# A change to a kernel

A Trainium2 kernel in Tile for eight cores. Each change is traced through the code before it is run; then its result is given, and at the end why.

## The inputs

From the reference program:

~~~python
D_MODEL = 1024
BATCH = 1
SEQ = 512
DEPTH = 1
GRID_W = 64
CTX_LEN = 256
RET_HEADS = 4
RET_QK_DIM = 256
RET_V_DIM = 512
RET_CHUNK = 128
CONV_DIM = D_MODEL
CONV_WIDTH = 31
D_FF = 2816
ROPE_BASE = 10000.0
EPS = 1e-6
N_MOD = 9
RET_QK_W = RET_HEADS * RET_QK_DIM
RET_V_W = RET_HEADS * RET_V_DIM
K0 = RET_QK_W
V0 = 2 * RET_QK_W
G0 = V0 + RET_V_W
C0 = G0 + RET_V_W
GA0 = C0 + 2 * CONV_DIM
GB0 = GA0 + D_MODEL
IN_WIDTH = GB0 + D_MODEL
IN_SPLITS = (K0, V0, G0, C0, GA0, GB0)
kernel_name = 'hybrid_retention_conformer_dit'
F32 = jnp.float32
_first_inputs = setup_float32
_narrow_inputs = setup_float32
~~~

The reference program's inputs, by name, type and shape, before any split over the cores:

~~~text
x: bfloat16 [1, 512, 1024]
c: bfloat16 [1, 1024]
ctx: bfloat16 [1, 256, 1024]
c_ctx: bfloat16 [1024]
w_mod: bfloat16 [1, 1024, 9216]
b_mod: bfloat16 [1, 9216]
norm_ffn1: bfloat16 [1, 1024]
w_ffn1_in: bfloat16 [1, 1024, 5632]
w_ffn1_out: bfloat16 [1, 2816, 1024]
norm_mix: bfloat16 [1, 1024]
w_in: bfloat16 [1, 1024, 10240]
ret_decay_f: bfloat16 [1, 4]
ret_decay_b: bfloat16 [1, 4]
ret_gn_w: bfloat16 [1, 2048]
w_ret_out: bfloat16 [1, 2048, 1024]
conv_w: bfloat16 [1, 31, 1024]
conv_b: bfloat16 [1, 1024]
conv_ln_w: bfloat16 [1, 1024]
conv_ln_b: bfloat16 [1, 1024]
w_conv_out: bfloat16 [1, 1024, 1024]
w_out: bfloat16 [1, 1024, 1024]
norm_ffn2: bfloat16 [1, 1024]
w_ffn2_in: bfloat16 [1, 1024, 5632]
w_ffn2_out: bfloat16 [1, 2816, 1024]
final_norm: bfloat16 [1024]
~~~

## The kernel

This version passes the check below.

~~~python
import numpy as np
from concourse import mybir
import concourse.bass as bass
BF = mybir.dt.bfloat16
F32 = mybir.dt.float32
ACT = mybir.ActivationFunctionType
OP = mybir.AluOpType
AX = mybir.AxisListType
EPS = 1e-6
G8 = [list(range(8))]
SZ = (128, 128, 96)
LNEXP = "natural_log_exp_and_others"
SILU = "silu_and_others"
CC, CA, CB = 0, 1, 2
def input_shard_spec():
    e = ("core_a", "core_b", "hbm")
    return {
        "c": (None, e), "c_ctx": (e,), "w_mod": (None, e, None), "ctx": (None, e, None),
        "conv_b": (None, e), "conv_ln_w": (None, e), "conv_ln_b": (None, e),
        "ret_gn_w": (None, e), "conv_w": (None, None, e),
        "w_ffn1_out": (None, e, None), "w_ffn2_out": (None, e, None), "w_out": (None, e, None),
        "w_ret_out": (None, None, e), "w_conv_out": (None, None, e),
    }
def kernel(tc, ins, outs):
    nc = tc.nc
    out = outs[0]
    ds = bass.ds
    import ml_dtypes
    bf = ml_dtypes.bfloat16
    inv = 10000.0 ** (-np.arange(0, 128, 2, dtype=np.float64) / 128.0)
    p64 = np.arange(128) % 64
    sgn = np.where(np.arange(128) < 64, -1.0, 1.0)[:, None]
    ar = np.arange(8)[None, :] * inv[p64][:, None]
    ac = np.arange(64)[None, :] * inv[p64][:, None]
    rope = np.concatenate([np.cos(ar), np.cos(ac), sgn * np.sin(ar), sgn * np.sin(ac)], axis=1).astype(np.float32)
    rope_d = nc.inline_tensor(rope, name="rope_tab")
    cst = np.zeros((128, 192), np.float32)
    cst[:, 0:128] = np.eye(128)
    for j in range(2):
        for p in range(128):
            cst[p, 128 + j * 32 + j * 16 + p % 16] = 1.0
    cst_d = nc.inline_tensor(cst.astype(bf), name="cst_tab")
    sel = np.zeros((8, 8, 128), np.float32)
    for r in range(8):
        hh = r // 2
        sel[r, 2 * hh: 2 * hh + 2, :] = 1.0 / 512
    sel_d = nc.inline_tensor(sel.astype(bf), name="sel_tab")
    import contextlib
    st = contextlib.ExitStack()
    with st:
        wp = st.enter_context(tc.sbuf_pool(name="w", bufs=1))
        ap = st.enter_context(tc.sbuf_pool(name="a", bufs=1))
        tp_ = st.enter_context(tc.sbuf_pool(name="tmp", bufs=1))
        pp = st.enter_context(tc.psum_pool(name="ps", bufs=8))
        class TP:
            def tile(self, shape, dt, name, bufs=None):
                if bufs is not None:
                    return tp_.tile(shape, dt, name=name, bufs=bufs)
                if shape[-1] <= 32 and len(shape) == 2:
                    return tp_.tile(shape, dt, name=name, tag="tt", bufs=6)
                if dt == F32:
                    return tp_.tile(shape, dt, name=name, tag="tf", bufs=8)
                return tp_.tile(shape, dt, name=name, tag="tb", bufs=8)
        tp = TP()
        def psum():
            return pp.tile([128, 512], F32, name="ps")
        def psum_bf():
            return pp.tile([128, 1024], BF, name="psb", tag="ps")
        U1 = ap.tile([128, 3, 8, 8, 32], BF, name="U1")
        RX1 = ap.tile([128, 3, 8, 256], BF, name="RX1")
        U2 = ap.tile([128, 3, 8, 8, 32], BF, name="U2")
        WM = ap.tile([128, 8192], BF, name="WM")
        SM = ap.tile([128, 6144], BF, name="SM")
        wm0 = ap.tile([128, 2048], BF, name="wm0")
        MG0 = ap.tile([128, 8, 32], F32, name="MG0")
        MG1 = ap.tile([128, 8, 112], F32, name="MG1")
        wk = wp.tile([128, 8, 256], BF, name="wk")
        wv = wp.tile([128, 8, 256], BF, name="wv")
        def view(t, o, n, f32=False):
            a = t[:]
            if len(a.shape) == 5:
                a = a.rearrange("p a b c d -> p (a b c d)")
            elif len(a.shape) == 4:
                a = a.rearrange("p a b c -> p (a b c)")
            elif len(a.shape) == 3:
                a = a.rearrange("p a b -> p (a b)")
            a = a[:, o:o + n]
            return a.bitcast(F32) if f32 else a
        wm1 = WM[:, 0:7168]
        dtmp = view(WM, 0, 6144, True)
        OG = view(WM, 0, 8192).rearrange("p (r j f) -> p r j f", r=8, j=2)
        YC = view(U1, 0, 4096).rearrange("p (r f) -> p r f", r=8)
        SG = view(U1, 4096, 2048)[0:8].rearrange("p (a f) -> p a f", a=4)
        SL = view(RX1, 0, 2048)[0:8].rearrange("p (a f) -> p a f", a=4)
        RXw = view(RX1, 2048, 4096).rearrange("p (c r f) -> p c r f", c=2, r=8)
        U3 = U2[:, 0:2]
        FO = view(WM, 0, 8192)[0:64].rearrange("p (r d) -> p r d", r=8)
        xc = view(SM, 0, 1024)[0:32]
        xab = view(SM, 1024, 1024)[0:64]
        xn = view(SM, 4352, 1536, True).rearrange("p (c k i) -> p c k i", c=3, k=8)
        m1 = view(SM, 5888, 224, True).rearrange("p (a b) -> p a b", b=2)
        P = view(SM, 0, 3072).rearrange("p (k f) -> p k f", k=6)
        oT = view(SM, 3072, 1024).rearrange("p (j f) -> p j f", j=2)
        rgs = view(SM, 4096, 1024).rearrange("p (j f) -> p j f", j=2)
        yv = view(SM, 5120, 1024, True)
        st.enter_context(tc.manual_schedule())
        ccol = wp.tile([128, 2], BF, name="ccol")
        cstt = wp.tile([128, 192], BF, name="cstt")
        ident = cstt[:, 0:128]
        for i in range(2):
            nc.sync.dma_start(out=wm0[:, i * 1024:(i + 1) * 1024], in_=ins["w_mod"][0, :, i * 1024:(i + 1) * 1024])
        nc.scalar.dma_start(out=ccol[:, 0:1], in_=ins["c"][0, :].rearrange("(a b) -> a b", b=1))
        nc.scalar.dma_start(out=ccol[:, 1:2], in_=ins["c_ctx"][:].rearrange("(a b) -> a b", b=1))
        nc.sync.dma_start(out=xc, in_=ins["ctx"][0])
        nc.scalar.dma_start(out=cstt[:], in_=cst_d[:])
        nc.scalar.preload_act_table_set(SILU)
        def r128(t):
            return t.rearrange("(a b) -> a b", b=128)
        bm = ins["b_mod"][0, :]
        rows0 = wp.tile([24, 128], BF, name="rows0")
        rows1 = wp.tile([108, 128], BF, name="rows1")
        nc.gpsimd.dma_start(out=rows0[0:16, :], in_=r128(bm[0:2048]))
        nc.gpsimd.dma_start(out=rows0[16:24, :], in_=r128(ins["norm_ffn1"][0, :]))
        dec = wp.tile([128, 2, 4], BF, name="dec")
        nc.gpsimd.dma_start(out=dec[:, 0, :], in_=ins["ret_decay_f"][0:1, :].to_broadcast([128, 4]))
        nc.gpsimd.dma_start(out=dec[:, 1, :], in_=ins["ret_decay_b"][0:1, :].to_broadcast([128, 4]))
        pid = nc.partition_id()
        hd = pid // 2
        bulk = []
        def big(eng, out_, in_, depth=2):
            i = eng.dma_start(out=out_, in_=in_)
            if len(bulk) >= depth:
                tc.add_manual_dep(i.ins, bulk[-depth].ins.name, mybir.DependencyInfo(mybir.DependencyClass.Sync, mybir.DependencyReason.DATA), reason="few loads in flight")
            bulk.append(i)
        for t in range(2):
            nc.sync.dma_start(out=xab[t * 32:(t + 1) * 32, :], in_=ins["x"][0, ds(pid * 32 + t * 256, 32), :])
        def load_in(nm):
            w = wp.tile([128, 8, 2, 352], BF, name=nm, tag="ffn_in")
            src = ins[nm][0].rearrange("(k p) f -> p k f", p=128)
            for m in range(2):
                for kh in range(2):
                    big(nc.sync, w[:, kh * 4:kh * 4 + 4, m, :], src[:, kh * 4:kh * 4 + 4, ds(pid * 352 + m * 2816, 352)])
            return w
        def load_out(nm):
            w = wp.tile([128, 3, 1024], BF, name=nm, tag="ffn_out")
            big(nc.sync, w[:, 0:2, :], ins[nm][0, 0:256, :].rearrange("(t p) d -> p t d", p=128))
            nc.sync.dma_start(out=w[0:96, 2, :], in_=ins[nm][0, 256:352, :])
            return w
        w1i = load_in("w_ffn1_in")
        cc_ctx = tc.collective(replica_groups=G8, sems=29, shared_outs=[MG0[:], MG1[:], U1[:], RX1[:], U2[:], WM[:], wk[:], wv[:]])
        cc = cc_ctx.__enter__()
        semi = [0]
        def bcast(dst, src, pat, **kw):
            s = cc.sems[semi[0]]
            semi[0] += 1
            cc.remote_dma_broadcast_einops(dst, src, remote_sem=s, **{("rearrange" if "S" in pat.split("->")[0] else "repeat"): pat}, **kw)
            cc.wait_inc(s, 16, acquire=[dst])
        AG = "R p f -> S p R f"
        w1o = load_out("w_ffn1_out")
        for i in range(4):
            big(nc.sync, wm1[:, i * 1792:(i + 1) * 1792], ins["w_mod"][0, :, 2048 + i * 1792:2048 + (i + 1) * 1792])
        win = ins["w_in"][0].rearrange("(k p) f -> p k f", p=128)
        def load_win(nm, off, n, w=None):
            w = w or wp.tile([128, 8, n], BF, name=nm)
            big(nc.sync, w[:], win[:, :, ds(off, n)])
            return w
        load_win("wk", hd * 256 + 1024, 256, wk)
        load_win("wv", pid * 256 + 2048, 256, wv)
        wq = load_win("wq", hd * 256, 256)
        wca = load_win("wca", pid * 128 + 6144, 128)
        wcg = load_win("wcg", pid * 128 + 7168, 128)
        wrg = load_win("wrg", pid * 256 + 4096, 256)
        wga = load_win("wga", pid * 128 + 8192, 128)
        wgb = load_win("wgb", pid * 128 + 9216, 128)
        wro = wp.tile([128, 16, 128], BF, name="wro")
        big(nc.sync, wro[:], ins["w_ret_out"][0].rearrange("(k p) f -> p k f", p=128))
        wco = wp.tile([128, 8, 128], BF, name="wco")
        big(nc.sync, wco[:], ins["w_conv_out"][0].rearrange("(k p) f -> p k f", p=128))
        wo = wp.tile([128, 1024], BF, name="wo")
        big(nc.sync, wo[:], ins["w_out"][0])
        epsb = wp.tile([128, 1], F32, name="epsb")
        nc.vector.memset(epsb[:], EPS)
        lnq = wp.tile([128, 1], F32, name="lnq")
        nc.vector.memset(lnq[:], float(np.log(1.0 / 16)))
        ones1 = wp.tile([128, 1], BF, name="ones1")
        nc.vector.memset(ones1[:], 1.0)
        onesm = wp.tile([128, 128], BF, name="onesm")
        nc.vector.memset(onesm[:], 1.0 / 1024)
        cf = wp.tile([128, 2], F32, name="cf")
        nc.scalar.activation(cf[:], ccol[:], ACT.Silu)
        nc.scalar.preload_act_table_set(LNEXP)
        cs = wp.tile([128, 4], BF, name="cs")
        nc.vector.tensor_copy(cs[:, 0:2], cf[:])
        nc.vector.tensor_sub(cs[:, 2:4], cf[:], cs[:, 0:2])
        pcol0 = psum_bf()
        nc.tensor.transpose(pcol0[:, 0:24], rows0[:], cstt[0:24, 0:24])
        col0 = wp.tile([128, 24], F32, name="col0")
        nc.vector.tensor_scalar(col0[:, 0:16], pcol0[:, 0:16], 0.125, None, op0=OP.mult)
        nc.vector.tensor_scalar(col0[:, 8:16], col0[:, 8:16], 0.125, None, op0=OP.add)
        nc.vector.tensor_copy(col0[:, 16:24], pcol0[:, 16:24])
        pm = psum()
        for b in range(16):
            nc.tensor.matmul(pm[:, 4 * b:4 * b + 4], wm0[:, b * 128:(b + 1) * 128], cs[:], start=True, stop=True)
        m0 = wp.tile([128, 16, 2], F32, name="m0")
        pmv = pm[:, 0:64].rearrange("p (b v) -> p b v", v=4)
        nc.vector.tensor_add(m0[:], pmv[:, :, 0:2], col0[:, 0:16].unsqueeze(2).to_broadcast([128, 16, 2]))
        nc.vector.tensor_add(m0[:], pmv[:, :, 2:4], m0[:])
        bcast(MG0[:], m0[:].rearrange("p a b -> p (a b)"), AG)
        h = ap.tile([128, 3, 8, 32], F32, name="h")
        def hc(c):
            return h[:, c]
        def flat(a):
            return a.rearrange("p k i -> p (k i)")
        px2 = psum_bf()
        for k in range(8):
            nc.tensor.transpose(px2[:, k * 64:(k + 1) * 64], xab[:, k * 128:(k + 1) * 128], cstt[0:64, 0:64])
        for c in (CA, CB):
            nc.vector.tensor_copy(hc(c), px2[:, 0:512].rearrange("p (k c i) -> p c k i", k=8, c=2)[:, c - 1])
        px = psum_bf()
        for k in range(8):
            nc.tensor.transpose(px[:, k * 32:(k + 1) * 32], xc[:, k * 128:(k + 1) * 128], cstt[0:32, 0:32])
        def square(c):
            sq = tp.tile([128, 256], BF, name="sq")
            nc.scalar.activation(sq[:], flat(hc(c)), ACT.Square)
            return sq
        def stat_mm(sq):
            p = psum()
            for k in range(8):
                nc.tensor.matmul(p[:, 0:32], onesm[:], sq[:, k * 32:(k + 1) * 32], start=(k == 0), stop=(k == 7))
            return p
        def rstd(p):
            rb = tp.tile([128, 32], F32, name="rb")
            nc.scalar.activation(rb[:], p[:, 0:32], ACT.Ln, bias=epsb[:])
            nc.scalar.activation(rb[:], rb[:], ACT.Exp, scale=-0.5)
            return rb
        def bk(a):
            return a.unsqueeze(2).to_broadcast([128, 8, 32])
        def bi(rb):
            return rb[:].unsqueeze(1).to_broadcast([128, 8, 32])
        def shift_send(t, sh, dst):
            ub = tp.tile([128, 8, 32], BF, name="ub")
            nc.vector.tensor_add(ub[:], t, bk(sh))
            bcast(dst.rearrange("p r k i -> p r (k i)"), flat(ub[:]), AG)
        rs = {c: rstd(stat_mm(square(c))) for c in (CA, CB)}
        nc.vector.tensor_mul(xn[:, CA], hc(CA), bi(rs[CA]))
        MS = wp.tile([128, 32], F32, name="MS")
        nc.vector.tensor_reduce(MS[:], MG0[:].rearrange("p r f -> p f r"), axis=AX.X, op=OP.add)
        MSv = MS[:].rearrange("p (m k v) -> p m k v", m=2, v=2)
        A1 = wp.tile([128, 2, 8], F32, name="A1")
        for c in (CA, CB, CC):
            v = 1 if c == CC else 0
            if c == CC:
                nc.vector.tensor_copy(flat(hc(CC)), px[:, 0:256])
                rC = rstd(stat_mm(square(CC)))
                nc.vector.tensor_mul(xn[:, CC], hc(CC), bi(rC))
            if c == CB:
                nc.vector.tensor_mul(xn[:, CB], hc(CB), bi(rs[CB]))
            else:
                nc.vector.tensor_mul(A1[:, v, :], MSv[:, 1, :, v], col0[:, 16:24])
            nc.vector.tensor_mul(xn[:, c], xn[:, c], bk(A1[:, v, :]))
            shift_send(xn[:, c], MSv[:, 0, :, v], U1[:, c])
        lg = wp.tile([128, 2], F32, name="lg")
        dsel = wp.tile([128, 2, 1], F32, name="dsel")
        nc.vector.tensor_copy(dsel[:], dec[:, :, ds(hd, 1)])
        dflat = dsel[:].rearrange("p a b -> p (a b)")
        dabs = wp.tile([128, 2], F32, name="dabs")
        lgn = wp.tile([128, 2], F32, name="lgn")
        b1 = wp.tile([128, 2], F32, name="b1")
        nc.scalar.activation(dabs[:], dflat, ACT.Abs)
        nc.scalar.activation(dabs[:], dabs[:], ACT.Exp, scale=-1.0)
        nc.scalar.activation(dabs[:], dabs[:], ACT.Ln, bias=1.0)
        nc.vector.scalar_tensor_tensor(lg[:], dflat, 0.0, dabs[:], op0=OP.min, op1=OP.subtract)
        nc.vector.tensor_scalar(lgn[:], lg[:], -1.0, None, op0=OP.mult)
        nc.vector.scalar_tensor_tensor(b1[:, 0:1], lg[:, 0:1], 512.0, lnq[:], op0=OP.mult, op1=OP.add)
        nc.vector.scalar_tensor_tensor(b1[:, 1:2], lg[:, 1:2], 256.0, lnq[:], op0=OP.mult, op1=OP.add)
        nc.scalar.preload_act_table_set(SILU)
        ROW = {}
        pos = [0]
        def addrow(nm, src, n):
            ROW[nm] = pos[0]
            nc.gpsimd.dma_start(out=rows1[pos[0]:pos[0] + n, :], in_=src)
            pos[0] += n
        addrow("bm1", r128(bm[2048:9216]), 56)
        addrow("nm", r128(ins["norm_mix"][0, :]), 8)
        addrow("n2", r128(ins["norm_ffn2"][0, :]), 8)
        addrow("cw", ins["conv_w"][0, :, :], 31)
        addrow("cb", r128(ins["conv_b"][0, :]), 1)
        addrow("lw", r128(ins["conv_ln_w"][0, :]), 1)
        addrow("lb", r128(ins["conv_ln_b"][0, :]), 1)
        addrow("gn", r128(ins["ret_gn_w"][0, :]), 2)
        rope_t = wp.tile([128, 144], F32, name="rope_t")
        nc.gpsimd.dma_start(out=rope_t[:], in_=rope_d[:])
        selg = wp.tile([8, 128], BF, name="selg")
        nc.gpsimd.dma_start(out=selg[:], in_=sel_d[ds(pid, 1)].rearrange("r a b -> (r a) b"))
        fnw = wp.tile([32, 1024], BF, name="fnw")
        nc.gpsimd.dma_start(out=fnw[:], in_=ins["final_norm"][:].unsqueeze(0).to_broadcast([32, 1024]))
        def ffn_in(U, wi, c, tiles=False, fill=None):
            hb = tp.tile([128, 3, 256], BF, name="hid", bufs=3)
            for t in range(3):
                sz = SZ[t]
                ps = psum()
                for m in range(2):
                    for k in range(8):
                        nc.tensor.matmul(ps[:sz, m * 256:(m + 1) * 256], wi[:, k, m, t * 128:t * 128 + sz], U[:, :, k, :], start=(k == 0), stop=(k == 7))
                sa = tp.tile([128, 256], F32, name="sa")
                nc.scalar.activation(sa[:sz], ps[:sz, 0:256], ACT.Silu)
                if tiles:
                    v3 = "p (r j q) -> p r j q"
                    nc.vector.tensor_mul(hb[:sz, t, :].rearrange("p (j r q) -> p r j q", j=2, r=8), ps[:sz, 256:512].rearrange(v3, r=8, j=2), sa[:sz].rearrange(v3, r=8, j=2))
                else:
                    nc.vector.tensor_mul(hb[:sz, t, :], ps[:sz, 256:512], sa[:sz])
                if fill:
                    fill[t]()
            return hb
        def evac_split(pb, ps, d0, i):
            src = ps[:].rearrange("p (k s i) -> p k s i", k=2, s=8)
            dst = pb[:].rearrange("p s k i -> p k s i")[:, d0:d0 + 2]
            if i % 2 == 0:
                nc.scalar.copy(dst, src)
            else:
                nc.vector.tensor_copy(dst, src)
        A2A = "R p S f -> S p R f"
        def send_parts(pb, RX):
            bcast(RX, pb[:].rearrange("p s k i -> p s (k i)"), A2A)
        def ffn_out(wo_, hb, RX):
            pb = tp.tile([128, 8, 8, 32], BF, name="pb", bufs=2)
            for i in range(4):
                ps = psum()
                for d in range(2):
                    for t in range(3):
                        nc.tensor.matmul(ps[:, d * 256:(d + 1) * 256], wo_[:SZ[t], t, (2 * i + d) * 128:(2 * i + d + 1) * 128], hb[:SZ[t], t, :], start=(t == 0), stop=(t == 2))
                evac_split(pb, ps, 2 * i, i)
            send_parts(pb, RX)
        def part_sum(RX):
            p = psum()
            for r in range(8):
                nc.tensor.matmul(p[:, 0:256], ident, RX[:, r, :], start=(r == 0), stop=(r == 7))
            return p[:, 0:256].rearrange("p (k i) -> p k i", k=8)
        def resid(c, p, g):
            t = tp.tile([128, 8, 32], F32, name="rs")
            nc.vector.tensor_mul(t[:], p, bk(g))
            nc.vector.tensor_add(hc(c), hc(c), t[:])
        hbA = ffn_in(U1[:, CA], w1i, CA)
        hbB = ffn_in(U1[:, CB], w1i, CB)
        pcol = psum_bf()
        nc.tensor.transpose(pcol[:, 0:108], rows1[:], cstt[0:108, 0:108])
        col = wp.tile([128, 108], F32, name="col")
        nc.vector.tensor_copy(col[:], pcol[:, 0:108])
        nc.vector.tensor_scalar(col[:, 0:56], col[:, 0:56], 0.125, None, op0=OP.mult)
        for o in (16, 40):
            nc.vector.tensor_scalar(col[:, o:o + 8], col[:, o:o + 8], 0.125, None, op0=OP.add)
        def C(nm, i=0, n=1):
            return col[:, ROW[nm] + i:ROW[nm] + i + n]
        pm2 = psum()
        for b in range(56):
            nc.tensor.matmul(pm2[:, 4 * b:4 * b + 4], wm1[:, b * 128:(b + 1) * 128], cs[:], start=True, stop=True)
        pmv2 = pm2[:, 0:224].rearrange("p (b v) -> p b v", v=4)
        nc.vector.tensor_add(m1, pmv2[:, :, 0:2], col[:, 0:56].unsqueeze(2).to_broadcast([128, 56, 2]))
        nc.vector.tensor_add(m1, pmv2[:, :, 2:4], m1)
        bcast(MG1[:], m1.rearrange("p a b -> p (a b)"), AG)
        ffn_out(w1o, hbA, RX1[:, CA])
        MY = wp.tile([128, 56, 2], F32, name="MY")
        G1h = wp.tile([128, 2, 8], F32, name="G1h")
        A2 = wp.tile([128, 2, 8], F32, name="A2")
        SH2 = wp.tile([128, 2, 8], F32, name="SH2")
        A3 = wp.tile([128, 8], F32, name="A3")
        G3h = wp.tile([128, 8], F32, name="G3h")
        def mod_vectors():
            nc.vector.tensor_reduce(MY[:].rearrange("p i b -> p (i b)"), MG1[:].rearrange("p r f -> p f r"), axis=AX.X, op=OP.add)
            for v in range(2):
                nc.vector.tensor_scalar(G1h[:, v, :], MY[:, 0:8, v], 0.5, None, op0=OP.mult)
                nc.vector.tensor_copy(SH2[:, v, :], MY[:, 8:16, v])
                nc.vector.tensor_mul(A2[:, v, :], MY[:, 16:24, v], C("nm", 0, 8))
            nc.vector.tensor_mul(A3[:], MY[:, 40:48, 0], C("n2", 0, 8))
            nc.vector.tensor_scalar(G3h[:], MY[:, 48:56, 0], 0.5, None, op0=OP.mult)
        def sum_resid(c, RX, g):
            resid(c, part_sum(RX), g)
            return square(c)
        def norm_send(c, sq, A, sh, dst):
            p = stat_mm(sq)
            t = tp.tile([128, 8, 32], F32, name="ha")
            nc.vector.tensor_mul(t[:], hc(c), bk(A))
            nc.vector.tensor_mul(t[:], t[:], bi(rstd(p)))
            shift_send(t[:], sh, dst)
        def sr1(c):
            return sum_resid(c, RX1[:, c], G1h[:, 1 if c == CC else 0, :])
        def ns1(c, sq):
            v = 1 if c == CC else 0
            norm_send(c, sq, A2[:, v, :], SH2[:, v, :], U2[:, c])
        it, t1, e1, e2 = dtmp[:, 0:896], dtmp[:, 896:1792], dtmp[:, 1792:2432], dtmp[:, 2432:3072]
        nc.gpsimd.iota(it, [[1, 896]], base=-384, channel_multiplier=-1, allow_small_or_imprecise_dtypes=True)
        DS = wp.tile([128, 896], F32, name="DS")
        DC = wp.tile([128, 640], F32, name="DC")
        G3B = ap.tile([128, 1024], F32, name="G3B")
        def g3_rows():
            gh = wp.tile([128, 8], BF, name="gh")
            gl = wp.tile([128, 8], F32, name="gl")
            nc.vector.tensor_copy(gh[:], G3h[:])
            nc.vector.tensor_sub(gl[:], G3h[:], gh[:])
            ones_b = wp.tile([128, 128], BF, name="ones_b")
            nc.vector.memset(ones_b[:], 1.0)
            ghf = wp.tile([128, 8], F32, name="ghf")
            nc.vector.tensor_copy(ghf[:], gh[:])
            for hf in range(2):
                dg = tp.tile([128, 2, 4, 128], BF, name="dg", bufs=2)
                for k in range(4):
                    nc.vector.tensor_scalar(dg[:, 0, k, :], ident, ghf[:, hf * 4 + k:hf * 4 + k + 1], None, op0=OP.mult)
                    nc.vector.tensor_scalar(dg[:, 1, k, :], ident, gl[:, hf * 4 + k:hf * 4 + k + 1], None, op0=OP.mult)
                keep["dg%d" % hf] = dg
            keep["ob"] = ones_b
        def g3_mm():
            for hf in range(2):
                p = psum()
                for a in range(2):
                    nc.tensor.matmul(p[:], keep["ob"][:], keep["dg%d" % hf][:, a].rearrange("p k f -> p (k f)"), start=(a == 0), stop=(a == 1))
                nc.scalar.copy(G3B[:, hf * 512:(hf + 1) * 512], p[:])
        cdiag = wp.tile([128, 31, 128], BF, name="cdiag")
        def diag(a, b):
            for j in range(a, b):
                nc.vector.tensor_scalar(cdiag[:, j, :], ident, C("cw", j), None, op0=OP.mult)
        keep = {}
        def fill_c0():
            diag(0, 12)
            mod_vectors()
        def fill_c1():
            keep["A"] = sr1(CA)
        def fill_c2():
            nc.scalar.preload_act_table_set(LNEXP)
            ns1(CA, keep["A"])
        hbC = ffn_in(U1[:, CC], w1i, CC, fill=[fill_c0, fill_c1, fill_c2])
        ffn_out(w1o, hbB, RX1[:, CB])
        diag(12, 31)
        ffn_out(w1o, hbC, RX1[:, CC])
        kT = ap.tile([128, 2, 768], BF, name="kT")
        qT = ap.tile([128, 2, 512], BF, name="qT")
        V = ap.tile([128, 6, 256], BF, name="V")
        yp = ap.tile([128, 544], BF, name="yp")
        nc.vector.memset(yp[:, 0:15], 0.0)
        nc.vector.memset(yp[:, 527:544], 0.0)
        def proj(w, j, c, p=None):
            if p is None:
                p = psum()[:, 0:256]
            for k in range(8):
                nc.tensor.matmul(p, w[:, k, j * 128:(j + 1) * 128], U2[:, c, :, k, :], start=(k == 0), stop=(k == 7))
            return p
        def tokens(c):
            uc = tp.tile([128, 8, 256], BF, name="uc", bufs=1)
            nc.vector.tensor_copy(uc[:].rearrange("p k (r i) -> p r k i", r=8), U2[:, c])
            return uc
        def vproj(c, j, uc):
            p = psum()
            for k in range(8):
                nc.tensor.matmul(p[:, 0:256], uc[:, k, j * 128:(j + 1) * 128], wv[:, k, :], start=(k == 0), stop=(k == 7))
            t = 4 + j if c == CC else 2 * (c - 1) + j
            nc.scalar.copy(V[:, t, :], p[:, 0:256])
        def rope_evac(p, dst, part, c0):
            cos = rope_t[:, 0:8] if part == 0 else rope_t[:, 8:72]
            sin = rope_t[:, 72:80] if part == 0 else rope_t[:, 80:144]
            if part == 0:
                cos, sin = cos[:, c0 // 64:c0 // 64 + 4], sin[:, c0 // 64:c0 // 64 + 4]
            sw = tp.tile([128, 256], F32, name="sw")
            nc.scalar.copy(sw[0:64, :], p[64:128, :])
            nc.scalar.copy(sw[64:128, :], p[0:64, :])
            ta = tp.tile([128, 256], F32, name="ta")
            def v3(a):
                return a.rearrange("p (r c) -> p r c", c=64)
            def bc(tab):
                if part == 0:
                    return tab.unsqueeze(2).to_broadcast([128, 4, 64])
                return tab.unsqueeze(1).to_broadcast([128, 4, 64])
            nc.vector.tensor_mul(v3(ta[:]), v3(p), bc(cos))
            nc.gpsimd.tensor_mul(v3(sw[:]), v3(sw[:]), bc(sin))
            return ta, sw, dst
        def rope_add(r):
            nc.vector.tensor_add(r[2], r[0][:], r[1][:])
        def sigm(dst, src):
            nc.scalar.activation(dst, src, ACT.Tanh, scale=0.5)
            nc.vector.tensor_scalar(dst, dst, 0.5, 0.5, op0=OP.mult, op1=OP.add)
        def c0_(c):
            return (c - 1) * 256
        def cv_proj(c):
            p = psum()
            pa_ = proj(wca, 0, c, p[:, 0:256])
            pg_ = proj(wcg, 0, c, p[:, 256:512])
            return p
        def cv_evac(c, p):
            sg = tp.tile([128, 256], F32, name="sg")
            sigm(sg[:], p[:, 256:512])
            nc.vector.tensor_mul(yp[:, 15 + c0_(c):271 + c0_(c)], p[:, 0:256], sg[:])
        def rproj(w, d, j, c):
            return rope_evac(proj(w, j, c), d[:, j, c0_(c):c0_(c) + 256], j, c0_(c))
        ucA = tokens(CA)
        r1 = rproj(wk, kT, 0, CA)
        sqB = sr1(CB)
        r2 = rproj(wk, kT, 1, CA)
        rope_add(r1)
        r1 = rproj(wq, qT, 0, CA)
        ns1(CB, sqB)
        rope_add(r2)
        r2 = rproj(wq, qT, 1, CA)
        rope_add(r1)
        vproj(CA, 0, ucA)
        sqC = sr1(CC)
        vproj(CA, 1, ucA)
        rope_add(r2)
        rgA = [proj(wrg, 0, CA)]
        ns1(CC, sqC)
        nc.vector.tensor_scalar(t1, it, lgn[:, 1:2], None, op0=OP.mult)
        nc.vector.scalar_tensor_tensor(t1, it, lg[:, 0:1], t1, op0=OP.mult, op1=OP.min)
        nc.scalar.activation(DS[:], t1, ACT.Exp, bias=lnq[:])
        nc.scalar.activation(e1, it[:, 0:640], ACT.Exp, bias=b1[:, 0:1], scale=lg[:, 0:1])
        nc.scalar.activation(e2, it[:, 0:640], ACT.Exp, bias=b1[:, 1:2], scale=lgn[:, 1:2])
        nc.scalar.preload_act_table_set(SILU)
        rgA.append(proj(wrg, 1, CA))
        pcA = cv_proj(CA)
        nc.gpsimd.tensor_add(DC[:], e1, e2)
        w2i = load_in("w_ffn2_in")
        w2o = load_out("w_ffn2_out")
        RX2 = [view(w_, 0, 2048).rearrange("p (j f) -> p j f", j=2) for w_ in (wk, wv)]
        gaS = ap.tile([128, 512], BF, name="gaS")
        gbS = ap.tile([128, 512], BF, name="gbS")
        def scores(c):
            c0 = c0_(c)
            for kt in range(6):
                p = psum()
                for j in range(2):
                    nc.tensor.matmul(p[:, 0:256], kT[:, j, kt * 128:(kt + 1) * 128], qT[:, j, c0:c0 + 256], start=(j == 0), stop=(j == 1))
                if kt < 4:
                    tab = DS[:, 384 - kt * 128 + c0:640 - kt * 128 + c0]
                else:
                    tab = DC[:, 128 - (kt - 4) * 128 + c0:384 - (kt - 4) * 128 + c0]
                nc.vector.tensor_mul(P[:, kt, c0:c0 + 256], p[:, 0:256], tab)
        def pv(c):
            c0 = c0_(c)
            sqs = []
            for j in range(2):
                p = psum()
                for kt in range(6):
                    nc.tensor.matmul(p[:, 0:256], V[:, kt, j * 128:(j + 1) * 128], P[:, kt, c0:c0 + 256], start=(kt == 0), stop=(kt == 5))
                nc.vector.tensor_copy(oT[:, j, c0:c0 + 256], p[:, 0:256])
                sq = tp.tile([128, 256], BF, name="sq")
                nc.scalar.activation(sq[:], p[:, 0:256], ACT.Square)
                sqs.append((oT[:, j, c0:c0 + 256], sq[:]))
            return sqs
        def conv(c):
            c0 = c0_(c)
            pc = psum()
            for j in range(31):
                nc.tensor.matmul(pc[:, 0:256], cdiag[:, j, :], yp[:, j + c0:j + c0 + 256], start=(j == 0), stop=(j == 30))
            nc.scalar.activation(yv[:, c0:c0 + 256], pc[:, 0:256], ACT.Identity, bias=C("cb"))
            yb16 = tp.tile([128, 256], BF, name="yb16")
            nc.vector.tensor_copy(yb16[:], yv[:, c0:c0 + 256])
            sq = tp.tile([128, 256], BF, name="sq")
            nc.scalar.activation(sq[:], yv[:, c0:c0 + 256], ACT.Square)
            return [(yb16[:], sq[:])]
        def stats(srcs, c, Sd):
            c0 = c0_(c)
            stt = tp.tile([1, 4, 256], BF, name="stt", bufs=2)
            p1 = psum()
            p2 = psum()
            nn = len(srcs)
            for i, (b16, sq) in enumerate(srcs):
                nc.tensor.matmul(p1[0:1, 0:256], ones1[:], b16, start=(i == 0), stop=(i == nn - 1))
                nc.tensor.matmul(p2[0:1, 0:256], ones1[:], sq, start=(i == 0), stop=(i == nn - 1))
            for a, p in ((0, p1), (2, p2)):
                nc.scalar.copy(stt[:, a, :], p[0:1, 0:256])
                nc.vector.tensor_sub(stt[:, a + 1, :], p[0:1, 0:256], stt[:, a, :])
            bcast(Sd[:, :, c0:c0 + 256], stt[:], "R p a f -> S (R p) a f")
        def mean_var(Sd, c, sl):
            c0 = c0_(c)
            p1 = psum()
            p2 = psum()
            for p, o in ((p1, 0), (p2, 2)):
                for a in range(2):
                    nc.tensor.matmul(p[:, 0:256], sl, Sd[:, o + a, c0:c0 + 256], start=(a == 0), stop=(a == 1))
            va = tp.tile([128, 256], F32, name="va")
            nc.scalar.activation(va[:], p1[:, 0:256], ACT.Square)
            nc.vector.tensor_sub(va[:], p2[:, 0:256], va[:])
            nc.vector.tensor_scalar(va[:], va[:], 0.0, EPS, op0=OP.max, op1=OP.add)
            nc.scalar.activation(va[:], va[:], ACT.Ln)
            nc.scalar.activation(va[:], va[:], ACT.Exp, scale=-0.5)
            return p1[:, 0:256], va[:]
        def rg_gate(c, ps=None):
            c0 = c0_(c)
            for j in range(2):
                p = ps[j] if ps else proj(wrg, j, c)
                rgf = tp.tile([128, 256], F32, name="rgf")
                nc.scalar.activation(rgf[:], p, ACT.Silu)
                nc.vector.tensor_scalar(rgs[:, j, c0:c0 + 256], rgf[:], C("gn", j), None, op0=OP.mult)
        def gab(c):
            c0 = c0_(c)
            sigm(gaS[:, c0:c0 + 256], proj(wga, 0, c))
            sigm(gbS[:, c0:c0 + 256], proj(wgb, 0, c))
        def gn_send(mv, c):
            c0 = c0_(c)
            mu, rs = mv
            ob = tp.tile([128, 2, 256], BF, name="ob", bufs=2)
            for j in range(2):
                on = tp.tile([128, 256], F32, name="on")
                nc.vector.tensor_sub(on[:], oT[:, j, c0:c0 + 256], mu)
                nc.vector.tensor_mul(on[:], on[:], rs)
                nc.vector.tensor_mul(ob[:, j, :], on[:], rgs[:, j, c0:c0 + 256])
            bcast(OG[:, :, :, c0:c0 + 256], ob[:], "R p j f -> S p R j f")
        def conv_norm(mv, c):
            c0 = c0_(c)
            mu, rs = mv
            yn = tp.tile([128, 256], F32, name="yn")
            nc.vector.tensor_sub(yn[:], yv[:, c0:c0 + 256], mu)
            nc.vector.tensor_mul(yn[:], yn[:], rs)
            return yn
        def conv_send(yn, c):
            c0 = c0_(c)
            yb = tp.tile([128, 256], BF, name="yb")
            nc.scalar.activation(yb[:], yn[:], ACT.Silu, scale=C("lw"), bias=C("lb"))
            bcast(YC[:, :, c0:c0 + 256], yb[:], AG)
        def hsplit(c, src):
            hi = tp.tile([128, 8, 32], BF, name="hhi", bufs=2)
            lo = tp.tile([128, 8, 32], BF, name="hlo", bufs=2)
            nc.vector.tensor_copy(hi[:], src)
            nc.vector.tensor_sub(lo[:], src, hi[:])
            return hi, lo
        def merge(c):
            c0 = c0_(c)
            py = psum()
            pyr, pyc = py[:, 0:256], py[:, 256:512]
            for k in range(8):
                nc.tensor.matmul(pyc, wco[:, k, :], YC[:, k, c0:c0 + 256], start=(k == 0), stop=(k == 7))
            mb = tp.tile([128, 256], F32, name="mb")
            nc.vector.tensor_mul(mb[:], pyc, gbS[:, c0:c0 + 256])
            i = 0
            for j in range(2):
                for r in range(8):
                    nc.tensor.matmul(pyr, wro[:, r * 2 + j, :], OG[:, r, j, c0:c0 + 256], start=(i == 0), stop=(i == 15))
                    i += 1
            ma = tp.tile([128, 256], F32, name="ma")
            nc.vector.tensor_mul(ma[:], pyr, gaS[:, c0:c0 + 256])
            mbf = tp.tile([128, 256], BF, name="mbf")
            nc.vector.tensor_add(mbf[:], ma[:], mb[:])
            pb = tp.tile([128, 8, 8, 32], BF, name="pb", bufs=2)
            for i in range(4):
                ps = psum()
                for d in range(2):
                    nc.tensor.matmul(ps[:, d * 256:(d + 1) * 256], wo[:, (2 * i + d) * 128:(2 * i + d + 1) * 128], mbf[:], start=True, stop=True)
                for d in range(2):
                    k = 2 * i + d
                    src = ps[:, d * 256:(d + 1) * 256].rearrange("p (s i) -> p s i", s=8)
                    if k % 2 == 0:
                        nc.scalar.mul(pb[:, :, k, :], src, MY[:, 24 + k, 0:1])
                    else:
                        nc.vector.tensor_scalar(pb[:, :, k, :], src, MY[:, 24 + k, 0:1], None, op0=OP.mult)
            send_parts(pb, RXw[:, c - 1])
        rg_gate(CA, rgA)
        cv_evac(CA, pcA)
        pcB = cv_proj(CB)
        cv_evac(CB, pcB)
        r1 = rproj(wk, kT, 0, CB)
        g3_rows()
        r2 = rproj(wk, kT, 1, CB)
        rope_add(r1)
        ucB = tokens(CB)
        r1 = rproj(wq, qT, 0, CB)
        rope_add(r2)
        r2 = rproj(wq, qT, 1, CB)
        rope_add(r1)
        vproj(CB, 0, ucB)
        vproj(CB, 1, ucB)
        rope_add(r2)
        def sum3(c, hl):
            p = psum()
            for a in range(2):
                nc.tensor.matmul(p[:, 0:256], ident, hl[a][:].rearrange("p k i -> p (k i)"), start=(a == 0), stop=False)
            for r in range(8):
                nc.tensor.matmul(p[:, 0:256], ident, RXw[:, c - 1, r, :], start=False, stop=(r == 7))
            return p
        def norm3(c, p):
            pv_ = p[:, 0:256].rearrange("p (k i) -> p k i", k=8)
            sq = tp.tile([128, 256], BF, name="sq")
            nc.scalar.activation(sq[:], p[:, 0:256], ACT.Square)
            pm_ = stat_mm(sq)
            t = tp.tile([128, 8, 32], F32, name="ha")
            nc.vector.tensor_mul(t[:], pv_, bk(A3[:]))
            nc.vector.tensor_mul(t[:], t[:], bi(rstd(pm_)))
            shift_send(t[:], MY[:, 32:40, 0], U3[:, c - 1])
        def ffn2_out(hb, c):
            for j in range(2):
                pt = tp.tile([128, 1024], BF, name="pt", bufs=2)
                for hf in range(2):
                    ps = psum()
                    for t in range(3):
                        nc.tensor.matmul(ps[:], hb[:SZ[t], t, j * 128:(j + 1) * 128], w2o[:SZ[t], t, hf * 512:(hf + 1) * 512], start=(t == 0), stop=(t == 2))
                    nc.vector.tensor_mul(pt[:, hf * 512:(hf + 1) * 512], ps[:], G3B[:, hf * 512:(hf + 1) * 512])
                bcast(RX2[c - 1][:, j, :], pt[:], "R (S q) f -> S (R q) f", sizes={"q": 16})
        def ystart(hl):
            ys = []
            for hf in range(2):
                y = psum()
                for k in range(4):
                    for a in range(2):
                        nc.tensor.matmul(y[0:32, k * 128:(k + 1) * 128], hl[a][:, hf * 4 + k, :], ident, start=(k == 0 and a == 0), stop=False, skip_group_check=True)
                ys.append(y)
            return ys
        def final(ys, c):
            for hf in range(2):
                for j in range(2):
                    nc.tensor.matmul(ys[hf][0:32, :], cstt[:, 128 + j * 32:160 + j * 32], RX2[c - 1][:, j, hf * 512:(hf + 1) * 512], start=False, stop=(j == 1), skip_group_check=True)
            s2 = tp.tile([32, 4], F32, name="s2")
            jk = tp.tile([32, 512], BF, name="jk", bufs=1)
            nc.scalar.activation(jk[:], ys[0][0:32, :], ACT.Square, accum_out=s2[:, 0:1])
            nc.scalar.activation(jk[:], ys[1][0:32, :], ACT.Square, accum_out=s2[:, 1:2])
            nc.vector.tensor_add(s2[:, 2:3], s2[:, 0:1], s2[:, 1:2])
            nc.scalar.activation(s2[:, 3:4], s2[:, 2:3], ACT.Ln, bias=epsb[0:32, :], scale=1.0 / 1024)
            nc.scalar.activation(s2[:, 3:4], s2[:, 3:4], ACT.Exp, scale=-0.5)
            yo = tp.tile([32, 1024], BF, name="yo", bufs=1)
            for hf in range(2):
                nc.vector.scalar_tensor_tensor(yo[:, hf * 512:(hf + 1) * 512], ys[hf][0:32, :], s2[:, 3:4], fnw[:, hf * 512:(hf + 1) * 512], op0=OP.mult, op1=OP.mult)
            p0 = (c - 1) * 32
            bcast(FO[p0:p0 + 32], yo[:], AG)
            nc.sync.dma_start(out=out[0].rearrange("(c r p) d -> c p r d", c=2, r=8)[c - 1], in_=FO[p0:p0 + 32])
        csA = conv(CA)
        ucC = tokens(CC)
        pk = [proj(wk, j, CC) for j in range(2)]
        g3_mm()
        stats(csA, CA, SL)
        for j in range(2):
            nc.scalar.copy(kT[:, j, 512:768], pk[j])
        vproj(CC, 0, ucC)
        vproj(CC, 1, ucC)
        hlA = hsplit(CA, hc(CA))
        hlB = hsplit(CB, hc(CB))
        scores(CA)
        pga = proj(wga, 0, CA)
        osA = pv(CA)
        sigm(gaS[:, 0:256], pga)
        pgb = proj(wgb, 0, CA)
        sigm(gbS[:, 0:256], pgb)
        stats(osA, CA, SG)
        nc.scalar.preload_act_table_set(LNEXP)
        scores(CB)
        ynA = conv_norm(mean_var(SL, CA, onesm[0:8, :]), CA)
        osB = pv(CB)
        mvA = mean_var(SG, CA, selg[:])
        gn_send(mvA, CA)
        nc.scalar.preload_act_table_set(SILU)
        conv_send(ynA, CA)
        stats(osB, CB, SG)
        rg_gate(CB)
        nc.scalar.preload_act_table_set(LNEXP)
        csB = conv(CB)
        mvB = mean_var(SG, CB, selg[:])
        gn_send(mvB, CB)
        stats(csB, CB, SL)
        merge(CA)
        pga = proj(wga, 0, CB)
        pgb = proj(wgb, 0, CB)
        ynB = conv_norm(mean_var(SL, CB, onesm[0:8, :]), CB)
        nc.scalar.preload_act_table_set(SILU)
        conv_send(ynB, CB)
        sigm(gaS[:, 256:512], pga)
        sigm(gbS[:, 256:512], pgb)
        nc.scalar.preload_act_table_set(LNEXP)
        merge(CB)
        p3 = sum3(CA, hlA)
        norm3(CA, p3)
        hlA = hsplit(CA, p3[:, 0:256].rearrange("p (k i) -> p k i", k=8))
        p3 = sum3(CB, hlB)
        norm3(CB, p3)
        hlB = hsplit(CB, p3[:, 0:256].rearrange("p (k i) -> p k i", k=8))
        nc.scalar.preload_act_table_set(SILU)
        h2A = ffn_in(U3[:, 0], w2i, CA, tiles=True)
        ffn2_out(h2A, CA)
        yA = ystart(hlA)
        def fill_1():
            nc.scalar.preload_act_table_set(LNEXP)
            final(yA, CA)
            nc.scalar.preload_act_table_set(SILU)
        def nothing():
            pass
        h2B = ffn_in(U3[:, 1], w2i, CB, tiles=True, fill=[nothing, fill_1, nothing])
        nc.scalar.preload_act_table_set(LNEXP)
        ffn2_out(h2B, CB)
        yB = ystart(hlB)
        final(yB, CB)
        cc_ctx.__exit__(None, None, None)
~~~

## The check

Each version is built for the chip and then run in the instruction-level simulator with its race detector on. The run must end, and the outputs must be finite and agree with the reference within bounds. A version can fail by a data race, a semaphore race, a deadlock, NaN or inf, wrong values, a read of memory that it has not written, or a refusal by the build. The simulator fills memory that was never written with NaN and refuses most reads of bytes that still belong to an earlier tile. Tile gives a tile its slot at its first write; tiles of one tag take their slots in the order in which the code first writes them, while other ready work may be reordered; a deadlock over slots is found when the kernel is built.

## Change 1, to the kernel above

~~~diff
--- before.py
+++ after.py
@@ -53,7 +53,9 @@
         tp_ = st.enter_context(tc.sbuf_pool(name="tmp", bufs=1))
         pp = st.enter_context(tc.psum_pool(name="ps", bufs=8))
         class TP:
-            def tile(self, shape, dt, name, bufs=None):
+            def tile(self, shape, dt, name, bufs=None, tag=None):
+                if tag is not None:
+                    return tp_.tile(shape, dt, name=name, tag=tag, bufs=bufs)
                 if bufs is not None:
                     return tp_.tile(shape, dt, name=name, bufs=bufs)
                 if shape[-1] <= 32 and len(shape) == 2:
@@ -91,8 +93,8 @@
         OG = view(WM, 0, 8192).rearrange("p (r j f) -> p r j f", r=8, j=2)
         YC = view(U1, 0, 4096).rearrange("p (r f) -> p r f", r=8)
         SG = view(U1, 4096, 2048)[0:8].rearrange("p (a f) -> p a f", a=4)
-        SL = view(RX1, 0, 2048)[0:8].rearrange("p (a f) -> p a f", a=4)
-        RXw = view(RX1, 2048, 4096).rearrange("p (c r f) -> p c r f", c=2, r=8)
+        SL = view(RX1, 2048, 2048)[0:8].rearrange("p (a f) -> p a f", a=4)
+        RXw = [RX1[:, 0], RX1[:, 2]]
         U3 = U2[:, 0:2]
         FO = view(WM, 0, 8192)[0:64].rearrange("p (r d) -> p r d", r=8)
         xc = view(SM, 0, 1024)[0:32]
@@ -323,7 +325,7 @@
         def send_parts(pb, RX):
             bcast(RX, pb[:].rearrange("p s k i -> p s (k i)"), A2A)
         def ffn_out(wo_, hb, RX):
-            pb = tp.tile([128, 8, 8, 32], BF, name="pb", bufs=2)
+            pb = tp.tile([128, 8, 8, 32], BF, name="pb", tag="pb", bufs=2)
             for i in range(4):
                 ps = psum()
                 for d in range(2):
@@ -402,7 +404,7 @@
             ghf = wp.tile([128, 8], F32, name="ghf")
             nc.vector.tensor_copy(ghf[:], gh[:])
             for hf in range(2):
-                dg = tp.tile([128, 2, 4, 128], BF, name="dg", bufs=2)
+                dg = tp.tile([128, 2, 4, 128], BF, name="dg", tag="pt", bufs=2)
                 for k in range(4):
                     nc.vector.tensor_scalar(dg[:, 0, k, :], ident, ghf[:, hf * 4 + k:hf * 4 + k + 1], None, op0=OP.mult)
                     nc.vector.tensor_scalar(dg[:, 1, k, :], ident, gl[:, hf * 4 + k:hf * 4 + k + 1], None, op0=OP.mult)
@@ -444,7 +446,7 @@
                 nc.tensor.matmul(p, w[:, k, j * 128:(j + 1) * 128], U2[:, c, :, k, :], start=(k == 0), stop=(k == 7))
             return p
         def tokens(c):
-            uc = tp.tile([128, 8, 256], BF, name="uc", bufs=1)
+            uc = tp.tile([128, 8, 256], BF, name="uc", tag="pb", bufs=2)
             nc.vector.tensor_copy(uc[:].rearrange("p k (r i) -> p r k i", r=8), U2[:, c])
             return uc
         def vproj(c, j, uc):
@@ -595,11 +597,10 @@
             c0 = c0_(c)
             mu, rs = mv
             ob = tp.tile([128, 2, 256], BF, name="ob", bufs=2)
-            for j in range(2):
-                on = tp.tile([128, 256], F32, name="on")
-                nc.vector.tensor_sub(on[:], oT[:, j, c0:c0 + 256], mu)
-                nc.vector.tensor_mul(on[:], on[:], rs)
-                nc.vector.tensor_mul(ob[:, j, :], on[:], rgs[:, j, c0:c0 + 256])
+            on = tp.tile([128, 2, 256], F32, name="on", bufs=1)
+            nc.vector.tensor_sub(on[:], oT[:, :, c0:c0 + 256], mu.unsqueeze(1).to_broadcast([128, 2, 256]))
+            nc.vector.tensor_mul(on[:], on[:], rs.unsqueeze(1).to_broadcast([128, 2, 256]))
+            nc.vector.tensor_mul(ob[:], on[:], rgs[:, :, c0:c0 + 256])
             bcast(OG[:, :, :, c0:c0 + 256], ob[:], "R p j f -> S p R j f")
         def conv_norm(mv, c):
             c0 = c0_(c)
@@ -619,24 +620,31 @@
             nc.vector.tensor_copy(hi[:], src)
             nc.vector.tensor_sub(lo[:], src, hi[:])
             return hi, lo
-        def merge(c):
-            c0 = c0_(c)
-            py = psum()
-            pyr, pyc = py[:, 0:256], py[:, 256:512]
+        def merge_c(c):
+            c0 = c0_(c)
+            p = psum()
             for k in range(8):
-                nc.tensor.matmul(pyc, wco[:, k, :], YC[:, k, c0:c0 + 256], start=(k == 0), stop=(k == 7))
-            mb = tp.tile([128, 256], F32, name="mb")
-            nc.vector.tensor_mul(mb[:], pyc, gbS[:, c0:c0 + 256])
+                nc.tensor.matmul(p[:, 0:256], wco[:, k, :], YC[:, k, c0:c0 + 256], start=(k == 0), stop=(k == 7))
+            return p
+        def merge_cg(c, p):
+            mb = tp.tile([128, 256], F32, name="mb", bufs=2)
+            nc.vector.tensor_mul(mb[:], p[:, 0:256], gbS[:, c0_(c):c0_(c) + 256])
+            return mb
+        def merge_r(c):
+            c0 = c0_(c)
+            p = psum()
             i = 0
             for j in range(2):
                 for r in range(8):
-                    nc.tensor.matmul(pyr, wro[:, r * 2 + j, :], OG[:, r, j, c0:c0 + 256], start=(i == 0), stop=(i == 15))
+                    nc.tensor.matmul(p[:, 0:256], wro[:, r * 2 + j, :], OG[:, r, j, c0:c0 + 256], start=(i == 0), stop=(i == 15))
                     i += 1
+            return p
+        def merge_w(c, p, mb):
             ma = tp.tile([128, 256], F32, name="ma")
-            nc.vector.tensor_mul(ma[:], pyr, gaS[:, c0:c0 + 256])
+            nc.vector.tensor_mul(ma[:], p[:, 0:256], gaS[:, c0_(c):c0_(c) + 256])
             mbf = tp.tile([128, 256], BF, name="mbf")
             nc.vector.tensor_add(mbf[:], ma[:], mb[:])
-            pb = tp.tile([128, 8, 8, 32], BF, name="pb", bufs=2)
+            pb = tp.tile([128, 8, 8, 32], BF, name="pb", tag="pb", bufs=2)
             for i in range(4):
                 ps = psum()
                 for d in range(2):
@@ -648,42 +656,26 @@
                         nc.scalar.mul(pb[:, :, k, :], src, MY[:, 24 + k, 0:1])
                     else:
                         nc.vector.tensor_scalar(pb[:, :, k, :], src, MY[:, 24 + k, 0:1], None, op0=OP.mult)
-            send_parts(pb, RXw[:, c - 1])
-        rg_gate(CA, rgA)
-        cv_evac(CA, pcA)
-        pcB = cv_proj(CB)
-        cv_evac(CB, pcB)
-        r1 = rproj(wk, kT, 0, CB)
-        g3_rows()
-        r2 = rproj(wk, kT, 1, CB)
-        rope_add(r1)
-        ucB = tokens(CB)
-        r1 = rproj(wq, qT, 0, CB)
-        rope_add(r2)
-        r2 = rproj(wq, qT, 1, CB)
-        rope_add(r1)
-        vproj(CB, 0, ucB)
-        vproj(CB, 1, ucB)
-        rope_add(r2)
+            send_parts(pb, RXw[c - 1])
         def sum3(c, hl):
             p = psum()
             for a in range(2):
                 nc.tensor.matmul(p[:, 0:256], ident, hl[a][:].rearrange("p k i -> p (k i)"), start=(a == 0), stop=False)
             for r in range(8):
-                nc.tensor.matmul(p[:, 0:256], ident, RXw[:, c - 1, r, :], start=False, stop=(r == 7))
+                nc.tensor.matmul(p[:, 0:256], ident, RXw[c - 1][:, r, :], start=False, stop=(r == 7))
             return p
-        def norm3(c, p):
-            pv_ = p[:, 0:256].rearrange("p (k i) -> p k i", k=8)
+        def norm3a(c, p):
             sq = tp.tile([128, 256], BF, name="sq")
             nc.scalar.activation(sq[:], p[:, 0:256], ACT.Square)
-            pm_ = stat_mm(sq)
-            t = tp.tile([128, 8, 32], F32, name="ha")
-            nc.vector.tensor_mul(t[:], pv_, bk(A3[:]))
+            t = tp.tile([128, 8, 32], F32, name="ha3", bufs=2)
+            nc.vector.tensor_mul(t[:], p[:, 0:256].rearrange("p (k i) -> p k i", k=8), bk(A3[:]))
+            return t, sq
+        def norm3b(c, t, pm_):
             nc.vector.tensor_mul(t[:], t[:], bi(rstd(pm_)))
             shift_send(t[:], MY[:, 32:40, 0], U3[:, c - 1])
         def ffn2_out(hb, c):
             for j in range(2):
-                pt = tp.tile([128, 1024], BF, name="pt", bufs=2)
+                pt = tp.tile([128, 1024], BF, name="pt", tag="pt", bufs=2)
                 for hf in range(2):
                     ps = psum()
                     for t in range(3):
@@ -716,40 +708,63 @@
             p0 = (c - 1) * 32
             bcast(FO[p0:p0 + 32], yo[:], AG)
             nc.sync.dma_start(out=out[0].rearrange("(c r p) d -> c p r d", c=2, r=8)[c - 1], in_=FO[p0:p0 + 32])
+        def p3v(p):
+            return p[:, 0:256].rearrange("p (k i) -> p k i", k=8)
+        rg_gate(CA, rgA)
+        cv_evac(CA, pcA)
+        pcB = cv_proj(CB)
+        cv_evac(CB, pcB)
+        nc.scalar.preload_act_table_set(LNEXP)
+        r1 = rproj(wk, kT, 0, CB)
+        r2 = rproj(wk, kT, 1, CB)
+        rope_add(r1)
+        ucB = tokens(CB)
         csA = conv(CA)
+        rope_add(r2)
+        vproj(CB, 0, ucB)
+        stats(csA, CA, SL)
+        vproj(CB, 1, ucB)
         ucC = tokens(CC)
+        g3_rows()
         pk = [proj(wk, j, CC) for j in range(2)]
-        g3_mm()
-        stats(csA, CA, SL)
         for j in range(2):
             nc.scalar.copy(kT[:, j, 512:768], pk[j])
-        vproj(CC, 0, ucC)
-        vproj(CC, 1, ucC)
         hlA = hsplit(CA, hc(CA))
         hlB = hsplit(CB, hc(CB))
+        vproj(CC, 0, ucC)
+        ynA = conv_norm(mean_var(SL, CA, onesm[0:8, :]), CA)
+        vproj(CC, 1, ucC)
+        nc.scalar.preload_act_table_set(SILU)
+        conv_send(ynA, CA)
         scores(CA)
         pga = proj(wga, 0, CA)
         osA = pv(CA)
         sigm(gaS[:, 0:256], pga)
         pgb = proj(wgb, 0, CA)
+        stats(osA, CA, SG)
         sigm(gbS[:, 0:256], pgb)
-        stats(osA, CA, SG)
         nc.scalar.preload_act_table_set(LNEXP)
-        scores(CB)
-        ynA = conv_norm(mean_var(SL, CA, onesm[0:8, :]), CA)
-        osB = pv(CB)
+        r1 = rproj(wq, qT, 0, CB)
+        r2 = rproj(wq, qT, 1, CB)
+        rope_add(r1)
+        rope_add(r2)
         mvA = mean_var(SG, CA, selg[:])
         gn_send(mvA, CA)
         nc.scalar.preload_act_table_set(SILU)
-        conv_send(ynA, CA)
+        scores(CB)
+        g3_mm()
+        pcm = merge_c(CA)
+        osB = pv(CB)
+        mbA = merge_cg(CA, pcm)
+        rg_gate(CB)
         stats(osB, CB, SG)
-        rg_gate(CB)
         nc.scalar.preload_act_table_set(LNEXP)
         csB = conv(CB)
         mvB = mean_var(SG, CB, selg[:])
         gn_send(mvB, CB)
+        prA = merge_r(CA)
+        merge_w(CA, prA, mbA)
         stats(csB, CB, SL)
-        merge(CA)
         pga = proj(wga, 0, CB)
         pgb = proj(wgb, 0, CB)
         ynB = conv_norm(mean_var(SL, CB, onesm[0:8, :]), CB)
@@ -758,13 +773,17 @@
         sigm(gaS[:, 256:512], pga)
         sigm(gbS[:, 256:512], pgb)
         nc.scalar.preload_act_table_set(LNEXP)
-        merge(CB)
         p3 = sum3(CA, hlA)
-        norm3(CA, p3)
-        hlA = hsplit(CA, p3[:, 0:256].rearrange("p (k i) -> p k i", k=8))
+        tA, sqA = norm3a(CA, p3)
+        hlA = hsplit(CA, p3v(p3))
+        prB = merge_r(CB)
+        norm3b(CA, tA, stat_mm(sqA))
+        pcm = merge_c(CB)
+        merge_w(CB, prB, merge_cg(CB, pcm))
         p3 = sum3(CB, hlB)
-        norm3(CB, p3)
-        hlB = hsplit(CB, p3[:, 0:256].rearrange("p (k i) -> p k i", k=8))
+        tB, sqB = norm3a(CB, p3)
+        norm3b(CB, tB, stat_mm(sqB))
+        hlB = hsplit(CB, p3v(p3))
         nc.scalar.preload_act_table_set(SILU)
         h2A = ffn_in(U3[:, 0], w2i, CA, tiles=True)
         ffn2_out(h2A, CA)
~~~

### Trace

1. The diff in order.
 - `TP.tile` gains a `tag` argument.
 - `SL` moves to RX1 elements 2048..4095. `RXw` becomes `[RX1[:, 0], RX1[:, 2]]`.
 - `pb` and `uc` share tag "pb" (2 slots); `dg` and `pt` share "pt" (2 slots).
 - `gn_send` uses one [128,2,256] `on`, bufs=1.
 - `merge` splits into `merge_c`, `merge_cg`, `merge_r`, `merge_w`; `norm3` splits into `norm3a`, `norm3b`; `mb` and `ha3` get two own slots each.
 - The main sequence is reordered: `conv(CA)`, `stats(csA)` and `conv_send(ynA)` come earlier; the `wq` projections of CB, `g3_mm` and `rg_gate(CB)` move.

2. Layout of RX1, [128,3,8,256], 2048 elements per block, CC=0, CA=1, CB=2. `SL` = block 1, partitions 0..7, 4×512 = 2048 elements, an exact fit. `RXw[0]` is block 0 and `RXw[1]` block 2, each [128,8,256], the shape `send_parts` gave before. The three are disjoint. Both uses, in `merge_w` and `sum3`, index `RXw[c - 1]`.

3. Could a peer write this core's `SL` while `sr1(CA)` still reads block 1? A peer's `stats(csA, CA, SL)` needs its conv(CA), which reads `yp[:, j + c0:j + c0 + 256]` up to column 285, so both CA and CB columns, hence U2[CA] and U2[CB] from all eight cores. This core's U2[CA] send carries `hc(CA)` after `resid`, which consumed the `part_sum` of block 1. The send follows the read, so it is ordered.

4. Blocks 0 and 2 under `RXw`. A peer's `merge_w(CA)` needs OG CA from every core. This core's OG CA needs `pv(CA)`, hence kT and V of CC, hence U2[CC], which follows this core's `sr1(CC)` read of block 0. Block 2 is read by `sr1(CB)` before U2[CB] is sent, far earlier. Ordered as well.

5. `conv_send(ynA, CA)` now precedes `scores(CA)`. YC covers U1 elements 0..4095, blocks CC and CA. Can a peer's YC land while `ffn_in(U1[:, CC])` still reads? The new conv(CA) no longer waits for U2[CC], so that path is gone. A peer's `conv_norm` reads SL rows from all eight cores, this core's row included. That row comes from this core's `stats` matmuls, issued on TensorE after `hbC = ffn_in(...)`. The Trainium skill's page on TensorE states that matmuls start and complete in program order, so the ffn_in(CC) reads are finished when the row is sent. The suspicion closes on `nc.tensor.matmul(p1[0:1, 0:256], ones1[:], b16, ...)` standing after that ffn_in.

6. OG also moves earlier relative to other work. It overlays WM, where `dtmp` held `it`, `t1`, `e1`, `e2`. A peer sends OG CA only after SG CA from all cores; this core's SG comes from `pv(CA)` over all six kt, whose P used DS (from t1) and DC (kt 4, 5, from e1 and e2). All dtmp reads are therefore behind it. FO overlays OG: a peer's `final(yA, CA)` needs this core's RX2, whose matmuls stand after `prB = merge_r(CB)` on TensorE.

7. U3 overlays U2 blocks 0 and 1. U2[CC] is read by `ucC` and `pk`, U2[CA] by projections up to `pgb` of CA. `norm3b(CA)` at a peer needs RXw from this core, sent after all of these. Late `wga`/`wgb` reads of CB use block 2, outside U3.

8. Tag "pb", first writes: pb A slot 0, pb B slot 1, pb C slot 0, ucA slot 1, ucB slot 0, ucC slot 1, merge pb CA slot 0, merge pb CB slot 1. All are 2048 bf16. ucB waits for pb C's send, already issued; ucC waits for `vproj(CA, 1, ucA)`; the merge pb waits for `vproj(CB, 1, ucB)`, which stands earlier. No slot waits on a later instruction. Tag "pt": dg0, dg1, then four pt; the dg tiles are freed by `g3_mm` before `ffn2_out`. Both pairs match in size.

9. PSUM slots, eight. Among the holds: `pk` over hsplit only; `pga` of CA over two pv tiles; `pcm` over two pv tiles, before `mbA` reads it; `pga`, `pgb` of CB over two mean_var tiles; `prB` over one stat tile and pcm. Each reader follows within fewer than eight allocations, and none sits behind a later matmul. `mu` is read by `conv_norm` or `gn_send` immediately.

10. The "tf" and "tb" rings. r1 and r2 hold four tf tiles until the rope_adds; ynA holds one until `conv_send`. `csB` holds two tb tiles across `merge_w(CA)`, which adds one mbf. All within 8. hhi/hlo: the third hi needs `sum3(CA)`, the fourth `sum3(CB)`; both precede.

11. Data before use. kT and V of CB and CC are written before `scores(CA)` and `pv(CA)`; qT CB is written before `scores(CB)`; rgs CB before `gn_send(mvB, CB)`; G3B before `ffn2_out`; mbA is kept until `merge_w(CA, prA, mbA)`. `hsplit(CA, p3v(p3))` runs before p3 is rebound. No old `merge(` or `norm3(` call remains.

12. Operands of the new `gn_send`: oT in SBUF with `mu` in PSUM is one PSUM input, as the Trainium skill's PSUM page permits; `rs` and `rgs` are SBUF; output is SBUF. Broadcasting by `unsqueeze(1).to_broadcast` gives [128,2,256] on each side. Arithmetic is unchanged per j.

13. Activation sets: LNEXP is loaded before the first `mean_var(SL, CA...)`, SILU before `conv_send(ynA)` and both CA sigmoids, LNEXP before `mean_var(SG, CA...)`, SILU before `rg_gate(CB)`. Each Silu, Tanh, Ln and Exp falls under the set it used before.

14. Semaphores: 11 broadcasts up to U2, 8 for SL/SG/YC/OG, 2 RXw, 2 U3, 4 RX2, 2 FO = 29, equal to `sems=29`, each used once. The order is identical on all cores, and every send precedes its own wait, so no cross-core cycle forms. Space: on 2 KiB + mb 2 + ha3 2 = 6 KiB added; uc 4 + dg 4 = 8 KiB removed.

15. Weighing. Nothing traced fails. The riskiest new access is the earlier YC write over U1[CC], closed by TensorE order from ffn_in(CC) to the stats matmuls plus the all-core SL wait. Next is SL over RX1[CA], closed by the U2[CA] exchange. The forecast is a pass.

Verdict before the run: it passes the check (chance of passing: 86 in 100).

### Result

The version passed the check.

## Why change 1 passed

A near version failed with a data race:

~~~text
concourse.bass_interp.WorkerRaceCondition: Worker process crashed during simulation: 1 (exit code 1), 2 (exit code 1), 3 (exit code 1), 4 (exit code 1), 5 (exit code 1), 6 (exit code 1), 8 (exit code 1)
Worker 1 raised bass_rust.RaceCondition: Multi-core race on RX1_107: prior op issued by core 0, current op issued by core 2 (detected on core 0)
WRITE(RX1_107) without proper synchronization with prior op READ(RX1_107) which is core 0 PE instruction #806, but this WRITE is only synchronized with core 0 PE instructions through #772.
[cut]
~~~

From that version to this one:

~~~diff
--- before.py
+++ after.py
@@ -94,6 +94,6 @@
         YC = view(U1, 0, 4096).rearrange("p (r f) -> p r f", r=8)
         SG = view(U1, 4096, 2048)[0:8].rearrange("p (a f) -> p a f", a=4)
-        SL = view(RX1, 0, 2048)[0:8].rearrange("p (a f) -> p a f", a=4)
-        RXw = view(RX1, 2048, 4096).rearrange("p (c r f) -> p c r f", c=2, r=8)
+        SL = view(RX1, 2048, 2048)[0:8].rearrange("p (a f) -> p a f", a=4)
+        RXw = [RX1[:, 0], RX1[:, 2]]
         U3 = U2[:, 0:2]
         FO = view(WM, 0, 8192)[0:64].rearrange("p (r d) -> p r d", r=8)
@@ -657,5 +657,5 @@
                     else:
                         nc.vector.tensor_scalar(pb[:, :, k, :], src, MY[:, 24 + k, 0:1], None, op0=OP.mult)
-            send_parts(pb, RXw[:, c - 1])
+            send_parts(pb, RXw[c - 1])
         def sum3(c, hl):
             p = psum()
@@ -663,5 +663,5 @@
                 nc.tensor.matmul(p[:, 0:256], ident, hl[a][:].rearrange("p k i -> p (k i)"), start=(a == 0), stop=False)
             for r in range(8):
-                nc.tensor.matmul(p[:, 0:256], ident, RXw[:, c - 1, r, :], start=False, stop=(r == 7))
+                nc.tensor.matmul(p[:, 0:256], ident, RXw[c - 1][:, r, :], start=False, stop=(r == 7))
             return p
         def norm3a(c, p):
~~~

The change issues `stats(csA, CA, SL)` before `ucC = tokens(CC)` and `pk = [proj(wk, j, CC) ...]`. Of the U2 blocks, a core's SL send then waits only for U2[CA] and U2[CB], which conv needs through `yp`.

In the near version `SL = view(RX1, 0, 2048)` lies on block 0, the CC partials. A peer can therefore write there while another core's `sr1(CC)` still sums block 0. The message shows this: core 2's write to RX1 is ordered after core 0 PE instructions only through #772, while the read is #806. It names the tensor, not the statements, but a count fits: taking two PE instructions for each matmul or transpose in code order, #772 ends the `stat_mm` of `ns1(CB, sqB)`, which the U2[CB] send follows, and #806 is the first matmul of `part_sum(RX1[:, CC])`.

In the kernel before the change the same `SL` was safe. The `pk` matmuls, which read U2[CC] from all cores, stood before the `stats` matmuls on TensorE. Each U2[CC] send follows that core's `sr1(CC)`.

This version puts `SL` on block 1. Its reader `sr1(CA)` precedes the U2[CA] send, which every peer's conv waits for. `RXw` takes blocks 0 and 2. Its block 0 send comes after OG CA, hence after `pv(CA)` and U2[CC].

Rule, from code and message: a peer's push may reuse bytes only once its own waits cover the owner's last read.

The trace in hindsight. The forecast was right. Step 3 decided it, with step 4 for `RXw`; the near run bears on exactly the choice of block that step 3 closes.

Step 5, "The new conv(CA) no longer waits for U2[CC]": conv(CA) never did; before the change it already stood ahead of `pk`, and it was `stats` that followed the `pk` matmuls. The closure by TensorE order holds.

Step 9, "`pk` over hsplit only": the `nc.scalar.copy(kT[:, j, 512:768], pk[j])` lines stand before both hsplit calls, so no tile is held there. Its "none sits behind a later matmul" is also too strong: `sigm(gaS[:, 0:256], pga)` and `mbA = merge_cg(CA, pcm)` stand behind the evacuations of the two tiles that `pv` fills later; what holds is that fewer than eight tiles are allocated in between.

Recounted and right: 29 broadcasts, 6 KiB added against 8 KiB removed, slot order of "pb". The pass settles the doubts over YC, OG and slots for the checker; a chip was not run.

To carry over. When a remote push into reused bytes is issued earlier than before, trace which peer data the sender still waits for, and check that the owner's last read of those exact bytes precedes its send of that data.
